# A change to a kernel

A Trainium2 kernel in raw Bass for eight cores. Each change is traced through the code before it is run; then its result is given, and at the end why.

## The inputs

From the reference program:

~~~python
D_MODEL = 1024
BATCH = 1
SEQ = 1024
DEPTH = 1
CHUNK = 64
Q_BLOCK = 128
HEAD_DIM = 64
N_SB_HEADS = 8
N_FOX_HEADS = 8
SB_WIDTH = N_SB_HEADS * HEAD_DIM
FOX_WIDTH = N_FOX_HEADS * HEAD_DIM
N_BRANCHES = 2
D_FF = 2816
CONV_WIDTH = 3
EPS = 1e-6
OFF_SB = 0
OFF_FOX = OFF_SB + 3 * SB_WIDTH
OFF_FORGET = OFF_FOX + 3 * FOX_WIDTH
OFF_GATE = OFF_FORGET + N_FOX_HEADS
IN_COLS = OFF_GATE + N_BRANCHES * D_MODEL
kernel_name = "hybrid_stickbreak_fox_convffn"
_drawn_inputs = setup_inputs
def setup_inputs(seed: int = 0) -> dict:
    key = jax.random.key(seed)
    ks = jax.random.split(key, 16)
    nrm = lambda k, shape, fan_in: jax.random.normal(k, shape, jnp.float32) * fan_in ** -0.5
    gain = lambda k, shape: 1.0 + 0.1 * jax.random.normal(k, shape, jnp.float32)
    return {
        "x": jax.random.normal(ks[0], (BATCH, SEQ, D_MODEL), jnp.float32),
        "g_mix": gain(ks[1], (DEPTH, D_MODEL)),
        "w_in": nrm(ks[2], (DEPTH, D_MODEL, IN_COLS), D_MODEL),
        "b_forget": jax.random.uniform(ks[3], (DEPTH, N_FOX_HEADS), jnp.float32, 1.0, 5.0),
        "b_gate": 0.01 * jax.random.normal(ks[4], (DEPTH, N_BRANCHES * D_MODEL), jnp.float32),
        "g_q": gain(ks[5], (DEPTH, HEAD_DIM)),
        "g_k": gain(ks[6], (DEPTH, HEAD_DIM)),
        "w_o_sb": nrm(ks[7], (DEPTH, SB_WIDTH, D_MODEL), SB_WIDTH),
        "w_o_fox": nrm(ks[8], (DEPTH, FOX_WIDTH, D_MODEL), FOX_WIDTH),
        "w_out": nrm(ks[9], (DEPTH, D_MODEL, D_MODEL), D_MODEL),
        "g_ffn": gain(ks[10], (DEPTH, D_MODEL)),
        "w_up": nrm(ks[11], (DEPTH, D_MODEL, 2 * D_FF), D_MODEL),
        "conv_w": nrm(ks[12], (DEPTH, CONV_WIDTH, 2 * D_FF), CONV_WIDTH),
        "conv_b": 0.01 * jax.random.normal(ks[13], (DEPTH, 2 * D_FF), jnp.float32),
        "w_down": nrm(ks[14], (DEPTH, D_FF, D_MODEL), D_FF),
    }
def setup_inputs(seed=0):
    import zlib
    import numpy as np
    out = dict(_drawn_inputs(seed))
    spreads = {}
    factors = {'b_gate': 25.936, 'g_q': 3.476, 'g_k': 3.37, 'conv_b': 8.0}
    for name, (base, spread) in spreads.items():
        noise = np.random.default_rng([zlib.crc32(name.encode()), seed]).standard_normal(out[name].shape)
        drawn = base * np.exp(spread * noise) if base else spread * noise
        out[name] = __import__('jax').numpy.asarray(drawn.astype(out[name].dtype))
    for name, factor in factors.items():
        out[name] = (out[name] * factor).astype(out[name].dtype)
    return out
~~~

## The kernel

This version passes the check below. Parts that the changes do not touch are left out, as marked.

~~~python
from contextlib import ExitStack
import concourse.bass as bass
from concourse import mybir
F32 = mybir.dt.float32
F32R = mybir.dt.float32r
ALU = mybir.AluOpType
ACT = mybir.ActivationFunctionType
NCORES = 8
P = 128
S = 1024
D = 1024
H = 8
# ... lines 13 to 16 left out
KT = D // P
TB = S // P
HALF = 512
FT = FF // P
HALO = 2
T = P + HALO
OWN0 = S - T
PAIRS = H // 2
W = 1024
RAWS, LATE_RAWS, RING = 6, 2, 3
# ... lines 27 to 32 stand in the diff
C_CONV_B = 4 * KT + 6 * FT
C_GQ = C_CONV_B + 2 * FT
C_GK, C_BF, C_WF = C_GQ + 1, C_GQ + 2, C_GQ + 3
NCOLS = C_WF + KT * H
ORDER = [("v", SB, i) for i in range(4)]
ORDER += [("q", SB, p) for p in range(PAIRS - 1)]
for _p in range(PAIRS):
    ORDER += [("k", _p), ("q", FX, _p)] + [("q", SB, PAIRS - 1)] * (_p == 0)
ORDER += [("k", PAIRS)]
ORDER += [("v", FX, i) for i in range(4)]
for _p in range(3):
    ORDER += [("k", PAIRS + 1 + _p)] + [("gate", 3 * _p + j) for j in range(3)]
ORDER += [("gate", m) for m in range(9, 2 * KT)]
ORDER += [("branch", m) for m in range(KT)] + [("out", m) for m in range(KT)]
# ... lines 47 to 63 left out
    return ORDER[w][0] in ("q", "gate", "branch", "out", "up")
# ... lines 65 to 97 left out
def build(nc, xt, wall, cols_in, mats_in, hmask_in, pad_in, out):
    cum_dram = nc.dram_tensor("neg_cum_forget", (H, S), F32, kind="Internal").ap()
    with ExitStack() as ctx:
        def sb(name, shape, dt=F32):
            return ctx.enter_context(nc.sbuf_tensor(name, shape, dt))
        def ps(name):
            return ctx.enter_context(nc.psum_tensor(name, [P, 2 * HALF], F32))
        def sem(name):
            return ctx.enter_context(nc.semaphore(name))
# ... lines 107 to 113 left out
        kk = sb("k_split", [P, 4, S], F32R)
        prob_t = sb("prob", [P, 3 * S])
        prob_buf = [prob_t[:, S * j:S * j + S] for j in range(3)]
        pt_t = sb("prob_turned", [P, 2 * KT * T], F32R)
        pt = pt_t[:, 0:4 * HALF].rearrange("p (f k s t) -> p f k s t", f=2, k=4, s=2)
        q_t = sb("q_split", [P, 2 * KT * T], F32R)
        qhl = q_t[:].rearrange("p (m e s t) -> p m e s t", m=PAIRS, e=2, s=2)
        wf = pt_t[:, 0:5 * KT * H].rearrange("p (k r h) -> p k r h", k=KT, r=5)
        pth = sb("halo_prob_turned", [P, TB, 2, HALO * H], F32R)
        rms_t = sb("token_scale", [P, KT * T])
        rms = rms_t[:, 0:S]
        stage_t = sb("stage", [P, KT * T])
        stage = [stage_t[:, HALF * c:HALF * c + HALF] for c in range(2)]
        o_t = sb("attn_out", [P, KT * T])
        o_full = o_t[:].rearrange("p (k t) -> p k t", k=KT)
        cum_t = sb("cum", [P, KT * T])
        cum = cum_t[:, 0:S]
        qf_t = sb("q_full", [P, PAIRS * T])
        qf = qf_t[:].rearrange("p (m t) -> p m t", m=PAIRS)
# ... lines 133 to 139 stand in the diff
        ident, head_ones = mats[:, 0, :], mats[:, 1, :]
        wf_full = cols[:, C_WF:C_WF + KT * H].rearrange("p (k h) -> p k h", k=KT).unsqueeze(2).broadcast_to([P, KT, 4, H])
        identr = sb("identr", [P, P], F32R)
        maskr = sb("maskr", [P, 2, P], F32R)
        hmask = sb("halo_mask", [2 * H, 2, T])
        ones = sb("ones", [P, P])
        small = sb("small", [P, 4 + TB + 4 * H])
        eps, gqs, rcol = small[:, 0:1], small[:, 1:2], small[:, 4:4 + TB]
        row_max, den, rden = (small[:, 12 + 9 * j:21 + 9 * j] for j in range(3))
        gates_by = [t.rearrange("p (m b t) -> p m b t", m=n, b=2)[:, j] for t, n in (
            (prob_t[:, 3 * S - 6 * T:3 * S], 3), (qf_t[:], 2), (rms_t[:, 0:6 * T], 3)) for j in range(n)]
        gates = [gates_by[m // 2][:, m % 2, :] for m in range(2 * KT)]
        mix = cum_t[:].rearrange("p (k t) -> p k t", k=KT)
        h2 = rms_t[:].rearrange("p (k t) -> p k t", k=KT)
        sq2 = [norm[:, T * j:T * j + T] for j in range(1, 4)]
        cum_halo = stage_t[0:2 * H, 0:S]
        act_t = v_t[:, 0:FT * 2 * P].rearrange("p (f s t) -> p f s t", f=FT, s=2)
        raw += [o_t[:, 0:W], cum_t[:, 0:W]]
        x_own = prob_t[:, 0:KT * T].rearrange("p (k t) -> p k t", k=KT)
        x2 = prob_t[:, KT * T:2 * KT * T].rearrange("p (k t) -> p k t", k=KT)
        y_tmp = [stage_t[:, 2 * T * j:2 * T * (j + 1)].rearrange("p (b t) -> p b t", b=2) for j in range(4)]
        u_full = [stage_t[:, 4 * T + 2 * T * j:4 * T + 2 * T * (j + 1)].rearrange("p (c t) -> p c t", c=2) for j in range(2)]
        r2 = norm[:, 0:T]
        u_conv_t = [prob_t[:, 2 * KT * T + 2 * P * j:2 * KT * T + 2 * P * (j + 1)].rearrange("p (c t) -> p c t", c=2) for j in range(2)]
        act_full = [otmp[:, P * j:P * j + P] for j in range(2)]
        out_t = o_t[:, 0:D]
# ... lines 166 to 174 stand in the diff
        out_bank = [trio[j][:, b, :] for j in (2, 0, 1) for b in range(2)]
        raw_in = [sem(f"raw_in{j}") for j in range(RAWS + LATE_RAWS)]
        w_high, low_v, low_g, w_used = sem("w_high"), sem("low_v"), sem("low_g"), sem("w_used")
        cols_sem, mats_sem, masks_sem, pad_sem = sem("cols_in"), sem("mats_in"), sem("masks_in"), sem("pad_in")
        ones_set, eps_set, gq_set = sem("ones_set"), sem("eps_set"), sem("gq_set")
        const_r, wf_high, wf_low = sem("const_r"), sem("wf_high"), sem("wf_low")
        squared, sq_added = sem("squared"), sem("sq_added")
        col_summed, row_summed, forget_done = sem("col_summed"), sem("row_summed"), sem("forget_done")
        col_ln, col_scale, row_ln, row_scale, own_scale = (sem(n) for n in ("col_ln", "col_scale", "row_ln", "row_scale", "own_sc"))
        v_done, v_high, v_low = sem("v_done"), sem("v_high"), sem("v_low")
        own_scaled, q_scaled, q_high, q_low = (sem(n) for n in ("own_scaled", "q_scaled", "q_high", "q_low"))
        q_sq, q_norm, q_ln, q_inv, q_normed = (sem(n) for n in ("q_sq", "q_norm", "q_ln", "q_inv", "q_normed"))
        f_crossed, f_summed, f_scaled, f_act, f_dve, cum_stored, cum_in, cum_halo_in = (sem(n) for n in (
            "f_crossed", "f_summed", "f_scaled", "f_act", "f_dve", "cum_stored", "cum_in", "cum_halo_in"))
        k_half, k_staged, k_sq, k_norm, k_ln, k_inv, k_normed, k_high, k_low = (sem(n) for n in (
            "k_half", "k_staged", "k_sq", "k_norm", "k_ln", "k_inv", "k_normed", "k_high", "k_low"))
        scored, halo_scored, score_free = sem("scored"), sem("halo_scored"), sem("score_free")
        absd, expd, lned, summed, scanned, sb_w = (sem(n) for n in ("absd", "expd", "lned", "summed", "scanned", "sb_w"))
# ... lines 193 to 199 stand in the diff
        y_mul, y_add = sem("y_mul"), sem("y_add")
        x_own_in, x2_done, x2_sq, ss_added, ss2, r2_ln, r2_done = (sem(n) for n in (
            "x_own_in", "x2_done", "x2_sq", "ss_added", "ss2", "r2_ln", "r2_done"))
        h2_done, u_normed = sem("h2_done"), sem("u_normed")
        u_tap2, u_tap1, u_conv, u_silu, a_full, a_high, a_low = (sem(n) for n in (
            "u_tap2", "u_tap1", "u_conv", "u_silu", "a_full", "a_high", "a_low"))
        half_done, out_copied, stored = sem("half_done"), [sem("out_copied0"), sem("out_copied1")], [sem("stored0"), sem("stored1")]
        def parts(w):
# ... lines 208 to 210 left out
            if kind == "keys":
                return kk[:, 2 * j, :], kk[:, 2 * j + 1, :]
# ... lines 213 to 217 left out
        def prob(a):
            return prob_buf[2 if a == SB_HALO else a % 2]
        def v_fx_bank(n):
            return turn_bank[1][n - 1] if n in (1, 2) else pjb[n % 2]
# ... lines 222 to 227 stand in the diff
            u = unit_index(a)
            return 2 * (u // 2 % 2) + u % 2
        def rows_of(a):
            lo, hi = slice(0, HD), slice(HD, P)
# ... lines 232 to 234 left out
        def _(sp):
# ... lines 236 to 254 left out
            sp.dma_start(o_t[0:H, 0:S], pad_in).then_inc(pad_sem, 16)
            for i in range(3, len(ITEMS)):
                if i == ITEM_OF_W[WIDX["k", 2]]:
                    sp.wait_ge(f_dve, 3)
                    sp.dma_start(cum_dram[:, :], cum[0:H, :]).then_inc(cum_stored, 16)
                if i == ITEM_OF_W[WIDX["out", 1]]:
                    sp.wait_ge(hq_picked, 2)
                    sp.dma_start(x_own, xt[:, :, OWN0:S].rearrange("k p t -> p k t")).then_inc(x_own_in, 16)
                load(i)
            sp.wait_ge(out_copied[1], 1)
            sp.dma_start(out[:, HALF:D], out_t[:, HALF:D]).then_inc(stored[1], 16)
            sp.wait_ge(stored[1], 16)
# ... lines 267 to 272 stand in the diff
            pool.tensor_copy(maskr[:], stage_t[:, 0:2 * P].rearrange("p (a b) -> p a b", a=2)).then_inc(const_r, 1)
            for kt in range(1, KT):
                pool.wait_ge(squared, kt + 1)
                if kt > 1:
# ... lines 277 to 287 stand in the diff
                i = ITEM_OF_W[w]
                pe.wait_ge(raw_in[RAW[i]], 16 * RAW_FILLS[i])
                for kt in kts:
                    if ready:
                        ready(kt)
                    mm = pe.matmul(o[:, 0:T], raw[RAW[i]][:, kt * P:(kt + 1) * P], moving[:, kt, :], start=kt == first, stop=kt == last)
                return mm
# ... lines 295 to 299 left out
            def v_sb(t, kts):
                for kt in kts:
                    hi, lo = (a[:, HALF * (kt % 2):HALF * (kt % 2) + HALF] for a in parts(kt // 2))
                    mm = v_step(v_bank[t], t, kt, hi, lo, kt == 0, kt == KT - 1)
                    if t == TB - 1 and kt % 2 == 1:
                        mm.then_inc(w_used, 1)
                return mm
            def forget(o, c):
                for kt in range(KT):
                    for part in range(2):
                        mm = pe.matmul(o[0:5 * H, :], wf[:, kt, :, :], xhl[:, kt, part, HALF * c:HALF * c + HALF],
                                       start=kt == 0 and part == 0, stop=kt == KT - 1 and part == 1)
                mm.then_inc(forget_done, 1)
# ... lines 313 to 316 left out
            def keys(p, c, kts):
                w = WIDX["k", p]
                split_ready(pe, w)
                hi, lo = (t.rearrange("p (k n) -> p k n", k=KT) for t in parts(w))
                for kt in kts:
                    xh, xl = (xhl[:, kt, s, HALF * c:HALF * c + HALF] for s in range(2))
                    pe.matmul(pjb[c], hi[:, kt, :], xh, start=kt == 0, stop=False)
                    pe.matmul(pjb[c], hi[:, kt, :], xl, start=False, stop=False)
                    mm = pe.matmul(pjb[c], lo[:, kt, :], xh, start=False, stop=kt == KT - 1)
                if kts[-1] == KT - 1:
                    mm.then_inc((k_half, w_used)[c], 1)
            def keys_norm(p, c):
                pe.wait_ge(k_sq, 2 * (p - PAIRS) + c + 1)
                pe.matmul(pjb[c], head_ones, norm[:, 0:HALF], start=True, stop=True).then_inc(k_norm, 1)
            def queries_norm():
                pe.wait_ge(q_sq, 1)
                pe.wait_ge(o_sum, 6)
                pe.wait_ge(h_sum, 1)
                pe.matmul(tp[:, 0:2 * T], head_ones, norm[:, 0:2 * T], start=True, stop=True)
                pe.matmul(pv[:, 0:2 * T], head_ones, norm[:, 2 * T:4 * T], start=True, stop=True).then_inc(q_norm, 1)
            def score(a):
# ... lines 338 to 340 left out
                group = 3 if br == FX else 2 if u == 2 * PAIRS - 2 or u == 2 * PAIRS - 1 else 1
                pe.wait_ge(q_high, group)
                pe.wait_ge(q_low, group)
                if a >= 2:
                    pe.wait_ge(score_free, a - 1)
                    pe.wait_ge(pt_high, 2 * u - 2)
                    pe.wait_ge(pt_low, 2 * u - 2)
                o = sc[a % 2]
                m, e = u % H // 2, u % 2
                for c in range(2):
                    keys_c = kk[:, k_slot(a), HALF * c:HALF * c + HALF]
                    pe.matmul(o[:, HALF * c:HALF * c + HALF], qhl[:, m, e, 0, HALO:T], keys_c, start=True, stop=False)
# ... lines 353 to 367 stand in the diff
                    score(a)
                score_halo(p)
            def weights_ready(a):
                if branch_of(a) == SB:
                    pe.wait_ge(sb_w, a + 1)
                else:
                    pe.wait_ge(fx_w, a - SB_HALO)
            def turn(a):
                weights_ready(a)
                for f in range(2):
                    for j in range(4):
                        mm = pe.transpose(turn_bank[a % 2][f][:, j * P:(j + 1) * P], prob(a)[:, (4 * f + j) * P:(4 * f + j + 1) * P], ident)
# ... lines 380 to 417 stand in the diff
                    mm.then_inc(hpv_done, 1)
            def halo_pick(br):
                pe.wait_ge(hq_act, br + 1)
# ... lines 421 to 427 stand in the diff
                w = WIDX["v", FX, 2 * hh]
                if n in (0, 3):
                    pe.wait_ge(k_ln, 1 if n == 0 else 2)
                elif n < 4:
                    pe.wait_ge(pt_high, 2 * H)
                    pe.wait_ge(pt_low, 2 * H)
                else:
                    pe.wait_ge(v_low, TB + (0 if n == 4 else n - 2) + 1)
                for kt in kts:
# ... lines 437 to 439 left out
                    mm = v_step(v_fx_bank(n)[:, 0:2 * P], t, kt, hi, lo, kt == 0, kt == KT - 1)
                    if t == TB - 1 and kt % 4 == 3:
                        mm.then_inc(w_used, 1)
                if t < TB - 1 and kts[-1] == KT - 1:
                    mm.then_inc(v_done, 1)
# ... lines 445 to 459 left out
            for kt in range(1, KT):
                pe.wait_ge(*low_done(ITEM_OF_X[kt]))
                split_ready(pe, kt // 2)
                for t in range(6):
                    mm = v_sb(t, [kt])
                    if kt == KT - 1:
                        mm.then_inc(v_done, 1)
            pe.wait_ge(sq_added, KT - 1)
            pe.wait_ge(ones_set, 1)
            for t in range(TB):
                mm = pe.matmul(pv[:, t:t + 1], prob_buf[2][:, t * P:(t + 1) * P], ones[:, 0:1], start=True, stop=True)
            mm.then_inc(col_summed, 1)
# ... lines 472 to 478 left out
            for c in range(2):
                mm = pe.matmul(sc[0][:, HALF * c:HALF * c + HALF], ones[:], prob_buf[2][:, HALF * c:HALF * c + HALF], start=True, stop=True)
            mm.then_inc(row_summed, 1)
# ... lines 482 to 486 left out
            for p in range(PAIRS):
                a, b = heads_of(p - 1)
                if p == 0:
                    pe.wait_ge(v_low, TB)
                else:
                    pe.wait_ge(q_scaled, Q_AT[FX, p - 1] + 1)
# ... lines 493 to 496 left out
                else:
                    pe.wait_ge(k_staged, 2 * p)
                    pe.wait_ge(q_scaled, Q_AT[SB, PAIRS - 1] + 1)
# ... lines 500 to 507 left out
                queries(FX, p)
                if p == 0:
                    pe.wait_ge(k_staged, 2)
                    queries(SB, PAIRS - 1)
# ... lines 512 to 518 left out
            keys(PAIRS, 0, range(KT))
            queries_norm()
            pe.wait_ge(k_staged, 2 * PAIRS)
            keys(PAIRS, 1, range(4))
# ... lines 523 to 531 stand in the diff
            keys_norm(PAIRS, 1)
            v_fx(0, range(4, KT))
            values(b)
            v_fx(1)
            v_fx(2)
            halo_weigh(SB)
            v_fx(3, range(4))
            halo_values(SB)
            v_fx(3, range(4, KT))
            v_fx(4)
            halo_pick(SB)
            v_fx(5)
            pe.wait_ge(v_low, TB + 3)
            score_pair(PAIRS)
            for n in range(6, 2 * TB):
                v_fx(n)
            for p in range(PAIRS + 1, 2 * PAIRS):
                a, b = heads_of(p - 1)
                g = 3 * (p - PAIRS - 1)
                if p == PAIRS + 1:
                    pe.wait_ge(v_low, 3 * TB - 1)
# ... lines 553 to 556 left out
                if p == PAIRS + 1:
                    pe.wait_ge(v_low, 3 * TB)
                else:
                    pe.wait_ge(g_scaled, g)
                keys(p, 1, range(4))
                keys_norm(p, 0)
                values(a)
                keys(p, 1, range(4, KT))
# ... lines 565 to 570 left out
                score_pair(p)
            a, b = heads_of(2 * PAIRS - 1)
            gate(9)
            gate(10)
# ... lines 575 to 581 stand in the diff
            gate(13)
            gate(14)
            halo_weigh(FX)
            gate(15)
            halo_values(FX)
            def branch(m, br):
# ... lines 588 to 590 left out
                elif m < 3:
                    pe.wait_ge(score_free, UNITS)
                    pe.wait_ge(pt_high, 4 * H)
                    pe.wait_ge(pt_low, 4 * H)
# ... lines 595 to 603 left out
            for m in range(KT):
                if m >= 3:
                    branch(m, SB)
                branch(m, FX).then_inc(w_used, 1)
# ... lines 608 to 626 left out
            def up(f, kts=range(KT)):
                for c in range(2):
# ... lines 629 to 637 left out
                    mm = plain(trio[f % 3][:, c, :], w, kts, h2, normed if f == 0 else None)
                    if kts[-1] == KT - 1:
                        mm.then_inc(w_used, 1)
            def down(f):
# ... lines 642 to 646 left out
                for c in range(2):
                    half = slice(HALF * c, HALF * c + HALF)
                    for s, t in ((0, hi), (0, lo), (1, hi)):
                        mm = pe.matmul(tv[:, half], act_t[:, f, s, :], t[:, half], start=False, stop=f == FT - 1 and s == 1)
# ... lines 651 to 667 left out
        def _(act):
# ... lines 669 to 697 left out
            def v_out(br, n):
                hh, t = divmod(n, TB)
                if br == SB:
# ... lines 701 to 704 left out
                    act.activation(v[:, t, :, 0, :], v_bank[t].rearrange("p (h d) -> p h d", h=H), ACT.Copy,
                                   scale=rcol[:, t:t + 1]).then_inc(v_high, 1)
# ... lines 707 to 709 left out
                else:
                    act.wait_ge(w_used, WIDX["v", FX, 2 * hh] + 2)
                act.wait_ge(hpv_done, 2)
                act.activation(v[:, t, 4 * hh:4 * hh + 4, 0, :], v_fx_bank(n)[:, 0:2 * P].rearrange("p (h d) -> p h d", h=4), ACT.Copy,
                               scale=rcol[:, t:t + 1]).then_inc(v_high, 1)
            def q_out(group):
                br, first, end = Q_GROUPS[group]
                if br == SB:
                    act.wait_ge(q_scaled, Q_AT[SB, end - 1] + 1)
                else:
                    act.wait_ge(q_normed, 1)
                    act.wait_ge(halo_scored, PAIRS)
# ... lines 722 to 725 left out
            def k_out(p, c):
                if p < PAIRS:
                    act.wait_ge(k_staged, 2 * p + c + 1)
                else:
                    act.wait_ge(k_normed, 2 * (p - PAIRS) + c + 1)
                if p >= 2:
                    act.wait_ge(halo_scored, p - 1)
# ... lines 733 to 736 left out
            def k_square(p, c):
# ... lines 738 to 740 left out
                if n:
                    act.wait_ge(k_normed, n)
                act.activation(norm[:, 0:HALF], stage[c], ACT.Square).then_inc(k_sq, 1)
            def k_inverse(p, c):
                n = 2 * (p - PAIRS) + c
                act.wait_ge(k_norm, n + 1)
                act.activation(norm[:, 0:HALF], pjb[c], ACT.Ln, scale=1.0 / HD, bias=eps).then_inc(k_ln, 1)
                act.wait_ge(k_ln, n + 1)
                act.activation(norm[:, 0:HALF], norm[:, 0:HALF], ACT.Exp, scale=-0.5).then_inc(k_inv, 1)
            def sb_exp(a):
                rows = slice(0, 2 * H if a == SB_HALO else P)
                if a == SB_HALO:
                    act.wait_ge(h_masked, 1)
                else:
# ... lines 755 to 761 stand in the diff
                rows = slice(0, 2 * H if a == SB_HALO else P)
                act.wait_ge(expd, a + 1)
                act.activation(prob(a)[rows, :], prob(a)[rows, :], ACT.Ln, bias=1.0).then_inc(lned, 1)
            def sb_end(a):
                rows = slice(0, 2 * H if a == SB_HALO else P)
                act.wait_ge(score_free, a + 1)
                act.activation(prob(a)[rows, :], prob(a)[rows, :], ACT.Exp).then_inc(sb_w, 1)
            def load_cum(x):
                act.wait_ge(cum_stored, 16)
                if x < H:
                    act.wait_ge(score_free, SB_HALO + 1 + x)
                    act.dma_start(cum, cum_dram[x:x + 1, :].to_broadcast([P, S])).then_inc(cum_in, 16)
                else:
                    act.wait_ge(k_low, 4 * PAIRS)
                    for k in range(HALO):
                        act.dma_start(cum_halo[H * k:H * k + H, :], cum_dram[:, :]).then_inc(cum_halo_in, 16)
            def fx_weights(a):
                x = a - SB_HALO - 1
                rows = slice(0, 2 * H if a == FX_HALO else P)
                act.wait_ge(score_free, a + 1)
                act.activation(prob(a)[rows, :], prob(a)[rows, :], ACT.Exp, scale=-1.0, bias=row_max[rows, x:x + 1],
                               accum_out=den[rows, x:x + 1]).then_inc(fx_exp, 1)
                if x + 1 < H:
                    load_cum(x + 1)
            def turn_out(a):
                for f in range(2):
# ... lines 788 to 791 left out
                    act.activation(pt[:, f, :, 0, :], turn_bank[a % 2][f].rearrange("p (k t) -> p k t", k=4), ACT.Copy).then_inc(pt_high, 1)
            def half_sum(a):
                u = unit_index(a)
                own, other = rows_of(a)
# ... lines 796 to 802 stand in the diff
                    act.wait_ge(hpv_done, 2 * br)
                tph = tp[:, 0:TB * 2 * H].rearrange("p (t r) -> p t r", t=TB)
                act.activation(pth[:, :, 0, :], tph, ACT.Copy).then_inc(hp_high, 1)
            def halo_copy(br):
                act.wait_ge(hpv_done, 2 * br + 1)
                act.activation(prob((SB_HALO, FX_HALO)[br])[0:4 * H, 0:HALF], tp[0:4 * H, :], ACT.Copy).then_inc(hq_act, 1)
            def halo_out(br):
# ... lines 810 to 816 stand in the diff
            act.wait_ge(cols_sem, 16)
            act.wait_ge(eps_set, 1)
            high_to(2)
            act.activation(wf[:, :, 0:4, :], wf_full, ACT.Copy).then_inc(wf_high, 1)
            high_to(13)
            act.wait_ge(col_summed, 1)
            act.activation(rcol, pv[:, 0:TB], ACT.Ln, scale=1.0 / D, bias=eps).then_inc(col_ln, 1)
            act.wait_ge(col_ln, 1)
            act.activation(rcol, rcol, ACT.Exp, scale=-0.5).then_inc(col_scale, 1)
            act.wait_ge(col_scale, 1)
            for t in range(TB - 1):
                v_out(SB, t)
            v_out(SB, TB - 1)
            act.wait_ge(row_summed, 1)
            act.activation(rms, sc[0][:], ACT.Ln, scale=1.0 / D, bias=eps).then_inc(row_ln, 1)
            act.wait_ge(row_ln, 1)
            act.activation(rms, rms, ACT.Exp, scale=-0.5).then_inc(row_scale, 1)
            high_through("k", 0)
            for c in range(2):
                act.wait_ge(forget_done, c + 1)
                act.activation(prob_buf[2][0:H, HALF * c:HALF * c + HALF], (pv, pjb[1])[c][4 * H:5 * H, :], ACT.Copy).then_inc(f_crossed, 1)
            act.wait_ge(f_scaled, 2)
            act.activation(prob_buf[2][0:H, :], prob_buf[2][0:H, :], ACT.Identity, bias=cols[0:H, C_BF:C_BF + 1]).then_inc(f_act, 1)
            act.wait_ge(f_act, 1)
            act.activation(cum[0:H, :], prob_buf[2][0:H, :], ACT.Abs).then_inc(f_act, 1)
            act.wait_ge(f_act, 2)
            act.activation(cum[0:H, :], cum[0:H, :], ACT.Exp, scale=-1.0).then_inc(f_act, 1)
            q_out(0)
            act.wait_ge(f_act, 3)
            act.activation(cum[0:H, :], cum[0:H, :], ACT.Ln, bias=1.0).then_inc(f_act, 1)
# ... lines 847 to 864 left out
                turn_out(b)
                if p == 1:
                    q_out(1)
            a, b = heads_of(PAIRS - 1)
# ... lines 869 to 874 stand in the diff
            sb_ln(b)
            high_through("v", FX, 1)
            sb_end(a)
            act.wait_ge(q_norm, 1)
            act.activation(norm[:, 0:2 * T], tp[:, 0:2 * T], ACT.Ln, scale=1.0 / HD, bias=eps)
            act.activation(norm[:, 2 * T:4 * T], pv[:, 0:2 * T], ACT.Ln, scale=1.0 / HD, bias=eps).then_inc(q_ln, 1)
            act.wait_ge(q_ln, 1)
            act.activation(norm[:], norm[:], ACT.Exp, scale=-0.5).then_inc(q_inv, 1)
# ... lines 883 to 886 left out
            sb_exp(SB_HALO)
# ... lines 888 to 923 left out
                half_sum(b)
                k_out(p, 1)
                if p + 1 < 2 * PAIRS:
                    high_through("k", p + 1)
# ... lines 928 to 933 stand in the diff
            turn_out(b)
            fx_weights(FX_HALO)
            act.preload_act_table_set("sigmoid_and_others")
            half_sum(b)
            def sigmoid(m):
                n = CB_GATE + KT * (m % 2) + m // 2
                act.wait_ge(g_scaled, m + 1)
                act.activation(gates[m], gates[m], ACT.Sigmoid, bias=cols[:, n:n + 1]).then_inc(g_sig, 1)
            halo_weights(FX)
            for m in range(6):
                sigmoid(m)
            halo_copy(FX)
            for m in range(6, 12):
                sigmoid(m)
            halo_out(FX)
# ... lines 949 to 951 left out
            def channels_out(m):
                act.wait_ge(x2_done, m + 1)
                act.activation(h2[:, m, :], x2[:, m, :], ACT.Copy, scale=cols[:, CG_FFN + m:CG_FFN + m + 1]).then_inc(h2_done, 1)
# ... lines 955 to 960 left out
            act.activation(r2, out_bank[0][:, 0:T], ACT.Ln, scale=1.0 / D, bias=eps).then_inc(r2_ln, 1)
            act.wait_ge(r2_ln, 1)
            act.activation(r2, r2, ACT.Exp, scale=-0.5).then_inc(r2_done, 1)
            def conv_start(f):
# ... lines 965 to 967 left out
                for c in range(2):
                    n = c * FT + f
                    act.activation(u_conv_t[f % 2][:, c, :], u_full[f % 2][:, c, HALO:T], ACT.Identity,
                                   scale=cols[:, C_TAP[2] + n:C_TAP[2] + n + 1], bias=cols[:, C_CONV_B + n:C_CONV_B + n + 1]).then_inc(u_tap2, 1)
# ... lines 972 to 974 left out
            def act_out(f):
                act.wait_ge(a_full, f + 1)
                act.activation(act_t[:, f, 0, :], act_full[f % 2], ACT.Copy).then_inc(a_high, 1)
# ... lines 978 to 997 left out
        def _(dve):
            low_at = [0]
            def low_to(n):
                for i in range(low_at[0], n):
# ... lines 1002 to 1006 left out
                    if kind == "x":
                        dve.scalar_tensor_tensor(out=xhl[:, w, 1, :], in0=t, scalar=cols[:, CG_MIX + w:CG_MIX + w + 1],
                                                 in1=xhl[:, w, 0, :].bitcast(F32), op0=ALU.mult, op1=ALU.subtract).then_inc(low_v, 1)
                    else:
                        hi, lo = parts(w)
                        dve.tensor_tensor(lo, t, hi.bitcast(F32), ALU.subtract).then_inc(low_v, 1)
# ... lines 1013 to 1015 left out
            def v_out(br, n):
# ... lines 1017 to 1019 left out
                dve.wait_ge(v_high, n + 1 + (TB if br == FX else 0))
                dve.scalar_tensor_tensor(out=v[:, t, h, 1, :], in0=src.rearrange("p (h d) -> p h d", d=HD), scalar=rcol[:, t:t + 1],
                                         in1=v[:, t, h, 0, :].bitcast(F32), op0=ALU.mult, op1=ALU.subtract).then_inc(v_low, 1)
            def q_full(br, p):
                dve.wait_ge(w_used, WIDX["q", br, p] + 1)
                if br == FX:
                    dve.wait_ge(q_low, 1 if p < PAIRS - 1 else 2)
                dve.scalar_tensor_tensor(out=qf[:, p, :], in0=q_bank[br][p][:, 0:T], scalar=HD ** -0.5 if br == SB else 1.0, in1=rown[:],
                                         op0=ALU.mult, op1=ALU.mult).then_inc(q_scaled, 1)
            def q_out(group):
# ... lines 1030 to 1035 left out
                d.then_inc(q_low, 1)
            def k_full(p, c):
# ... lines 1038 to 1041 left out
                dve.tensor_tensor(stage[c], pjb[c], rms[:, HALF * c:HALF * c + HALF], ALU.mult).then_inc(k_staged, 1)
            def k_normal(p, c):
                n = 2 * (p - PAIRS) + c + 1
                dve.wait_ge(k_inv, n)
                dve.scalar_tensor_tensor(out=stage[c], in0=stage[c], scalar=cols[:, C_GK:C_GK + 1], in1=norm[:, 0:HALF],
                                         op0=ALU.mult, op1=ALU.mult).then_inc(k_normed, 1)
            def k_out(p, c):
                dve.wait_ge(k_high, 2 * p + c + 1)
                for a in heads_of(p):
                    own, other = rows_of(a)
                    half = slice(HALF * c, HALF * c + HALF)
                    d = dve.tensor_tensor(kk[other, k_slot(a), half], stage[c][own, :], kk[own, k_slot(a), half].bitcast(F32), ALU.subtract)
# ... lines 1054 to 1060 stand in the diff
                dve.tensor_tensor_scan(pr[:, ::-1], pr[:, ::-1], pr[:, ::-1], 0.0, ALU.add, ALU.bypass).then_inc(scanned, 1)
            def sb_log(a):
# ... lines 1063 to 1069 stand in the diff
                if a == FX_HALO:
                    dve.wait_ge(h_masked, 2)
                    dve.wait_ge(cum_halo_in, 16 * HALO)
                    bias = cum_halo
                else:
                    dve.wait_ge(scored, unit_index(a) + 1)
# ... lines 1076 to 1082 stand in the diff
                rows = slice(0, 2 * H if a == FX_HALO else P)
                dve.wait_ge(fx_exp, x + 1)
                dve.reciprocal(rden[rows, x:x + 1], den[rows, x:x + 1]).then_inc(inv_den, 1)
                dve.wait_ge(inv_den, x + 1)
                dve.tensor_scalar(prob(a)[rows, :], prob(a)[rows, :], rden[rows, x:x + 1], None, ALU.mult).then_inc(fx_w, 1)
            def turn_out(a):
                for f in range(2):
                    dve.wait_ge(pt_high, 2 * unit_index(a) + f + 1)
                    dve.tensor_tensor(pt[:, f, :, 1, :], turn_bank[a % 2][f].rearrange("p (k t) -> p k t", k=4), pt[:, f, :, 0, :].bitcast(F32),
                                      ALU.subtract).then_inc(pt_low, 1)
            def head_out(a):
# ... lines 1094 to 1116 stand in the diff
            def halo_weights(br):
                dve.wait_ge(hp_high, br + 1)
                tph = tp[:, 0:TB * 2 * H].rearrange("p (t r) -> p t r", t=TB)
                dve.tensor_tensor(pth[:, :, 1, :], tph, pth[:, :, 0, :].bitcast(F32), ALU.subtract).then_inc(hp_low, 1)
            def halo_copy(br):
# ... lines 1122 to 1128 stand in the diff
                dve.wait_ge(h_osum, 2 * br + 2)
                dve.tensor_tensor(o_full[:, 4 * br:4 * br + 4, 0:HALO], otmp_h[:, :, 0:HALO], otmp_h[:, :, HALO:2 * HALO], ALU.add).then_inc(h_odone, 1)
            def gate(m):
                dve.wait_ge(w_used, WIDX["gate", m] + 1)
# ... lines 1133 to 1140 left out
            dve.tensor_tensor(wf[:, :, 4, :], wf_full[:, :, 0, :], wf[:, :, 0, :].bitcast(F32), ALU.subtract).then_inc(wf_low, 1)
# ... lines 1142 to 1146 left out
            dve.tensor_copy(rown[:], rms[:, OWN0:S]).then_inc(own_scale, 1)
# ... lines 1148 to 1150 left out
            for c in range(2):
                dve.wait_ge(f_crossed, c + 1)
                logits = prob_buf[2][0:H, HALF * c:HALF * c + HALF]
                dve.tensor_tensor(logits, (pv, pjb[1])[c][0:H, :], logits, ALU.add).then_inc(f_summed, 1)
                dve.wait_ge(f_summed, c + 1)
                dve.tensor_tensor(logits, logits, rms[0:H, HALF * c:HALF * c + HALF], ALU.mult).then_inc(f_scaled, 1)
# ... lines 1157 to 1169 left out
            dve.tensor_tensor_scan(cum[0:H, :], cum[0:H, :], prob_buf[2][0:H, :], 0.0, ALU.add, ALU.subtract).then_inc(f_dve, 1)
# ... lines 1171 to 1246 left out
                head_out(b)
                k_out(p, 1)
                gate(g + 1)
                gate(g + 2)
# ... lines 1251 to 1263 stand in the diff
            turn_out(b)
            fx_weights(FX_HALO)
            gate(12)
            head_out(b)
            gate(13)
            halo_weights(FX)
            gate(14)
            gate(15)
            halo_copy(FX)
            halo_out(FX)
            for m in range(KT):
# ... lines 1275 to 1279 left out
                dve.tensor_tensor(mix[:, m, :], t[:, 0, :], t[:, 1, :], ALU.add).then_inc(y_add, 1)
            dve.wait_ge(x_own_in, 16)
            def square_sum(m):
                dve.wait_ge(x2_sq, m + 1)
                if m:
                    if m > 1:
                        dve.wait_ge(ss_added, m - 1)
                    dve.tensor_tensor(sq2[2], sq2[2] if m > 1 else sq2[0], sq2[m % 2], ALU.add).then_inc(ss_added, 1)
            for m in range(KT):
                dve.wait_ge(w_used, WIDX["out", m] + 1)
                dve.tensor_tensor(x2[:, m, :], out_bank[m % 6][:, 0:T], x_own[:, m, :], ALU.add).then_inc(x2_done, 1)
# ... lines 1291 to 1300 left out
            def act_low(f):
                dve.wait_ge(a_high, f + 1)
                dve.tensor_tensor(act_t[:, f, 1, :], act_full[f % 2], act_t[:, f, 0, :].bitcast(F32), ALU.subtract).then_inc(a_low, 1)
# ... lines 1304 to 1400 left out
~~~

## The check

Each version is built for the chip and then run in the instruction-level simulator with its race detector on. The run must end, and the outputs must be finite and agree with the reference within bounds. A version can fail by a data race, a semaphore race, a deadlock, NaN or inf, wrong values, a read of memory that it has not written, or a refusal by the build. The simulator fills memory that was never written with NaN and refuses most reads of bytes that still belong to an earlier tile.

## Change 1, to the kernel above

~~~diff
--- before.py
+++ after.py
@@ -27,6 +27,7 @@
 SB, FX = 0, 1
 UNITS = 2 * (H + 1)
 SB_HALO, FX_HALO = H, 2 * H + 1
+HALO_AT = 72
 DOWN_LAG, TAIL_LEAD = 4, 8
 CG_MIX, CG_FFN, CB_GATE = 0, KT, 2 * KT
 C_TAP = [4 * KT + 2 * FT * j for j in range(3)]
@@ -133,7 +134,7 @@
         norm = sb("norm", [P, PAIRS * T])
         otmp = sb("otmp", [P, 2 * P])
         otmp_h = sb("otmp_halo", [P, PAIRS, 2 * HALO])
-        hsum = sb("halo_scores", [P, TB, 2 * H])
+        halo_q = sb("halo_queries", [P, 2, HALO_AT + P], F32R)
         rown = sb("own_scale", [P, T])
         cols = sb("cols", [P, NCOLS])
         mats = sb("mats", [P, 2, P])
@@ -166,9 +167,11 @@
         pj, sc, tv = ps("project"), [ps("scores0"), ps("scores1")], ps("turn_and_values")
         pjb = [pj[:, 0:HALF], pj[:, HALF:]]
         tp, pv = tv[:, 0:HALF], tv[:, HALF:]
-        halo_ps = pv[:, 256:512].rearrange("p (h t s k) -> p h t s k", h=H, t=TB, s=2)
         turn_bank = [[t[:, 0:HALF], t[:, HALF:]] for t in sc]
-        values_bank = [pv, tp]
+        values_bank = [pv[:, 0:2 * P], pv[:, 2 * P:4 * P]]
+        halo_ps = tp
+        halo_low = [prob_t[:, 2 * S:2 * S + HALF], norm[:, 0:HALF]]
+        halo_z = [cum_t[0:2 * H, 0:S], sc[FX_HALO % 2][0:2 * H, :]]
         v_bank = [pjb[0], pjb[1], sc[0][:, 0:HALF], sc[0][:, HALF:], sc[1][:, 0:HALF], sc[1][:, HALF:], tp, pjb[0]]
         q_bank = {SB: [sc[1][:, 0:HALF], sc[1][:, HALF:], tp, pjb[1]], FX: [pjb[0]] * PAIRS}
         trio = [t[:].rearrange("p (b n) -> p b n", b=2) for t in (pj, sc[0], sc[1])]
@@ -193,7 +196,7 @@
         fx_exp, inv_den, fx_w = sem("fx_exp"), sem("inv_den"), sem("fx_w")
         turned, pt_high, pt_low, pv_used = sem("turned"), sem("pt_high"), sem("pt_low"), sem("pv_used")
         half_out, o_sum, o_done = sem("half_out"), sem("o_sum"), sem("o_done")
-        h_copied, h_sum, h_turned, h_masked = sem("h_copied"), sem("h_sum"), sem("h_turned"), sem("h_masked")
+        halo_q_in, h_low, h_sum, h_masked = sem("halo_q_in"), sem("h_low"), sem("h_sum"), sem("h_masked")
         hp_turned, hp_high, hp_low, hpv_done, hq_act, hq_dve, hq_picked, h_half, h_osum, h_odone = (sem(n) for n in (
             "hp_turned", "hp_high", "hp_low", "hpv_done", "hq_act", "hq_dve", "hq_picked", "h_half", "h_osum", "h_odone"))
         g_scaled, g_sig = sem("g_scaled"), sem("g_sig")
@@ -222,6 +225,10 @@
         def heads_of(p):
             a = 2 * p if p < PAIRS else 2 * p + 1
             return a, a + 1
+        def scores_of(a):
+            return halo_z[(SB_HALO, FX_HALO).index(a)] if a in (SB_HALO, FX_HALO) else sc[a % 2][:]
+        def halo_picked():
+            return tp[:, 0:H * 33].rearrange("p (m e x) -> p m e x", e=2, x=33)[:, :, :, 0:32:8]
         def branch_of(a):
             return SB if a <= SB_HALO else FX
         def k_slot(a):
@@ -267,6 +274,7 @@
         @block.gpsimd
         def _(pool):
             pool.memset(ones[:], 1.0).then_inc(ones_set, 1)
+            pool.memset(halo_q[:].bitcast(F32), 0.0)
             pool.wait_ge(mats_sem, 16)
             pool.tensor_copy(identr[:], ident).then_inc(const_r, 1)
             pool.wait_ge(masks_sem, 32)
@@ -277,11 +285,23 @@
                     pool.wait_ge(sq_added, kt - 1)
                 other = prob_buf[0] if kt == 1 else prob_buf[2]
                 pool.tensor_tensor(prob_buf[2], other, prob_buf[kt % 2], ALU.add).then_inc(sq_added, 1)
+            def halo_queries(p):
+                pool.wait_ge(q_low, 3 if p >= PAIRS else 2 if p == PAIRS - 1 else 1)
+                if p:
+                    pool.wait_ge(halo_scored, p)
+                for e in range(2):
+                    at = halo_q[:, e, HALO_AT:HALO_AT + 64].rearrange("p (s k n) -> p s k n", s=2, n=8)[:, :, 0:HALO, 0]
+                    o = pool.tensor_copy(at, qhl[:, p % PAIRS, e, :, 0:HALO].bitcast(F32))
+                o.then_inc(halo_q_in, 1)
             for i, (kind, w) in enumerate(ITEMS):
                 if splitter(i) == "pool":
                     hi, lo = parts(w)
+                    if ORDER[w][0] == "k" and ORDER[w][1] != PAIRS:
+                        halo_queries(ORDER[w][1] - 1)
                     pool.wait_ge(w_high, HIGH_COUNT[i])
                     pool.tensor_tensor(lo, raw[RAW[i]], hi.bitcast(F32), ALU.subtract).then_inc(low_g, 1)
+                    if ORDER[w] in (("k", PAIRS - 1), ("k", 2 * PAIRS - 1)):
+                        halo_queries(ORDER[w][1])
         @block.tensor
         def _(pe):
             def plain(o, w, kts, moving, ready=None, first=0, last=KT - 1):
@@ -353,15 +373,15 @@
                     pe.matmul(o[:, HALF * c:HALF * c + HALF], qhl[:, m, e, 1, HALO:T], keys_c, start=False, stop=c == 0)
                 pe.matmul(o[:, S - P:S], identr[:], maskr[:, br, :], start=False, stop=True).then_inc(scored, 1)
             def score_halo(p):
-                if p:
-                    pe.wait_ge(o_sum, 2 * p - 1)
+                pe.wait_ge(halo_q_in, p + 1)
                 if p == PAIRS:
                     pe.wait_ge(h_osum, 2)
                 for a in heads_of(p):
                     h = unit_index(a) % H
-                    for t in range(TB):
-                        mm = pe.matmul(halo_ps[:, h, t, :, :], kk[:, k_slot(a), t * P:(t + 1) * P],
-                                       qhl[:, h // 2, h % 2, :, 0:HALO], start=True, stop=True)
+                    for c in range(2):
+                        at = HALO_AT - 64 * c - h
+                        mm = pe.matmul(halo_ps, halo_q[:, h % 2, at:at + P], kk[:, k_slot(a), HALF * c:HALF * c + HALF],
+                                       start=h == 0 and c == 0, stop=h == H - 1 and c == 1)
                 mm.then_inc(halo_scored, 1)
             def score_pair(p):
                 for a in heads_of(p):
@@ -380,38 +400,27 @@
                     mm.then_inc(turned, 1)
             def values(a):
                 u = unit_index(a)
-                if u >= 2:
-                    pe.wait_ge(o_sum, u - 1)
-                if u % H == H - 2:
-                    pe.wait_ge(h_sum, u // H + 1)
+                if u:
+                    pe.wait_ge(o_sum, u)
                 if u in (H - 2, H - 1):
                     pe.wait_ge(q_ln, 1)
                 for f in range(2):
                     pe.wait_ge(pt_high, 2 * u + f + 1)
                     pe.wait_ge(pt_low, 2 * u + f + 1)
                     for j in range(4):
-                        mm = pe.matmul(values_bank[u % 2][:, 0:2 * P], v[:, 4 * f + j, u % H, :, :], pt[:, f, j, :, :],
+                        mm = pe.matmul(values_bank[u % 2], v[:, 4 * f + j, u % H, :, :], pt[:, f, j, :, :],
                                        start=f == 0 and j == 0, stop=f == 1 and j == 3)
                     mm.then_inc(pv_used, 1)
-            def halo_turn(br):
-                a = (SB_HALO, FX_HALO)[br]
-                pe.wait_ge(h_sum, br + 1)
-                pe.wait_ge(score_free, a - 1)
-                pe.wait_ge(pt_high, 2 * H * (br + 1) - 2)
-                pe.wait_ge(pt_low, 2 * H * (br + 1) - 2)
-                for t in range(TB):
-                    mm = pe.transpose(sc[a % 2][0:2 * H, t * P:(t + 1) * P], hsum[:, t, :], ident)
-                mm.then_inc(h_turned, 1)
             def halo_weigh(br):
                 a = (SB_HALO, FX_HALO)[br]
                 weights_ready(a)
-                pe.wait_ge(o_sum, H * (br + 1))
                 for t in range(TB):
                     mm = pe.transpose(tp[:, 2 * H * t:2 * H * (t + 1)], prob(a)[0:2 * H, t * P:(t + 1) * P], ident[0:2 * H, 0:2 * H])
                 mm.then_inc(hp_turned, 1)
             def halo_values(br):
                 pe.wait_ge(hp_high, br + 1)
                 pe.wait_ge(hp_low, br + 1)
+                pe.wait_ge(o_sum, H * (br + 1))
                 for c, bank in enumerate((tp, pv)):
                     for t in range(TB):
                         mm = pe.matmul(bank[0:4 * H, :], pth[:, t, :, :], v[:, t, 4 * c:4 * c + 4, :, :], start=t == 0, stop=t == TB - 1)
@@ -421,7 +430,7 @@
                 pe.wait_ge(hq_dve, br + 1)
                 hq = prob((SB_HALO, FX_HALO)[br])
                 for h in range(H):
-                    mm = pe.matmul(tp[:, 4 * h:4 * h + 4], hq[0:4 * H, P * h:P * h + P], ident[0:4 * H, h:4 * H:H], start=True, stop=True)
+                    mm = pe.transpose(tp[:, 4 * H * h:4 * H * (h + 1)], hq[0:4 * H, P * h:P * h + P], ident[0:4 * H, 0:4 * H])
                 mm.then_inc(hq_picked, 1)
             def v_fx(n, kts=range(KT)):
                 hh, t = divmod(n, TB)
@@ -523,9 +532,7 @@
             turn(a)
             keys(PAIRS, 1, range(4, 6))
             keys_norm(PAIRS, 0)
-            keys(PAIRS, 1, range(6, 7))
-            halo_turn(SB)
-            keys(PAIRS, 1, range(7, KT))
+            keys(PAIRS, 1, range(6, KT))
             values(a)
             turn(b)
             v_fx(0, range(4))
@@ -575,7 +582,6 @@
             turn(a)
             gate(11)
             values(a)
-            halo_turn(FX)
             turn(b)
             gate(12)
             values(b)
@@ -755,7 +761,7 @@
                     act.wait_ge(scored, a + 1)
                     if a >= 2:
                         act.wait_ge(turned, 2 * a - 2)
-                act.activation(prob(a)[rows, :], sc[a % 2][rows, :], ACT.Abs).then_inc(absd, 1)
+                act.activation(prob(a)[rows, :], scores_of(a), ACT.Abs).then_inc(absd, 1)
                 act.wait_ge(absd, a + 1)
                 act.activation(prob(a)[rows, :], prob(a)[rows, :], ACT.Exp, scale=-1.0).then_inc(expd, 1)
             def sb_ln(a):
@@ -796,7 +802,14 @@
                 act.wait_ge(pv_used, 2 * u + 2)
                 if u >= 2:
                     act.wait_ge(o_done, u - 1)
-                act.activation(otmp[own, :], values_bank[u % 2][other, 0:2 * P], ACT.Copy).then_inc(half_out, 1)
+                act.activation(otmp[own, :], values_bank[u % 2][other, :], ACT.Copy).then_inc(half_out, 1)
+            def halo_lows(br):
+                act.wait_ge(halo_scored, PAIRS * (br + 1))
+                if br:
+                    act.wait_ge(k_normed, 2 * PAIRS)
+                for at in (4 * H, 12 * H):
+                    o = act.activation(halo_low[br][at - 4 * H:at - 2 * H, :], halo_ps[at:at + 2 * H, :], ACT.Copy)
+                o.then_inc(h_low, 1)
             def halo_weights(br):
                 act.wait_ge(hp_turned, br + 1)
                 if br:
@@ -810,7 +823,7 @@
                 act.wait_ge(hq_picked, br + 1)
                 if br:
                     act.wait_ge(h_odone, br)
-                pvh = tp[:, 0:4 * H].rearrange("p (m e c) -> p m e c", e=2, c=4)
+                pvh = halo_picked()
                 act.activation(otmp_h[0:HD, :, :], pvh[HD:P, :, 0, :], ACT.Copy)
                 act.activation(otmp_h[HD:P, :, :], pvh[0:HD, :, 1, :], ACT.Copy).then_inc(h_half, 1)
             act.preload_act_table_set("natural_log_exp_and_others")
@@ -869,6 +882,7 @@
             sb_exp(a)
             sb_ln(a)
             half_sum(a - 1)
+            halo_lows(SB)
             act.wait_ge(q_scaled, 2 * PAIRS)
             act.activation(norm[:], qf_t[:], ACT.Square).then_inc(q_sq, 1)
             sb_exp(b)
@@ -928,6 +942,7 @@
             a, b = heads_of(2 * PAIRS - 1)
             load_cum(H)
             fx_weights(a)
+            halo_lows(FX)
             turn_out(a)
             fx_weights(b)
             half_sum(a)
@@ -1054,7 +1069,7 @@
                 d.then_inc(k_low, 1)
             def sb_sum(a):
                 rows = slice(0, 2 * H if a == SB_HALO else P)
-                pr, s = prob(a)[rows, :], sc[a % 2][rows, :]
+                pr, s = prob(a)[rows, :], scores_of(a)
                 dve.wait_ge(lned, a + 1)
                 dve.scalar_tensor_tensor(out=pr, in0=s, scalar=0.0, in1=pr, op0=ALU.max, op1=ALU.add).then_inc(summed, 1)
                 dve.wait_ge(summed, a + 1)
@@ -1063,7 +1078,7 @@
                 rows = slice(0, 2 * H if a == SB_HALO else P)
                 pr = prob(a)[rows, :]
                 dve.wait_ge(scanned, a + 1)
-                dve.tensor_tensor(pr, sc[a % 2][rows, :], pr, ALU.subtract).then_inc(score_free, 1)
+                dve.tensor_tensor(pr, scores_of(a), pr, ALU.subtract).then_inc(score_free, 1)
             def fx_bias(a):
                 x = a - SB_HALO - 1
                 rows = slice(0, 2 * H if a == FX_HALO else P)
@@ -1076,7 +1091,7 @@
                     dve.wait_ge(cum_in, 16 * (x + 1))
                     bias = cum
                 dve.wait_ge(turned, 2 * unit_index(a - 2 if a != SB_HALO + 2 else a - 4) + 2)
-                dve.tensor_tensor_reduce(out=prob(a)[rows, :], in0=sc[a % 2][rows, :], in1=bias[rows, :], scale=-1.0, scalar=3.0e38,
+                dve.tensor_tensor_reduce(out=prob(a)[rows, :], in0=scores_of(a), in1=bias[rows, :], scale=-1.0, scalar=3.0e38,
                                          op0=ALU.add, op1=ALU.min, accum_out=row_max[rows, x:x + 1]).then_inc(score_free, 1)
             def fx_weights(a):
                 x = a - SB_HALO - 1
@@ -1094,23 +1109,22 @@
                 u = unit_index(a)
                 own = rows_of(a)[0]
                 dve.wait_ge(half_out, u + 1)
-                dve.tensor_tensor(otmp[own, :], values_bank[u % 2][own, 0:2 * P], otmp[own, :], ALU.add).then_inc(o_sum, 1)
+                dve.tensor_tensor(otmp[own, :], values_bank[u % 2][own, :], otmp[own, :], ALU.add).then_inc(o_sum, 1)
                 dve.wait_ge(o_sum, u + 1)
                 dve.tensor_tensor(o_full[own, u // 2, HALO:T], otmp[own, 0:P], otmp[own, P:2 * P], ALU.add).then_inc(o_done, 1)
             def halo_sum(br):
-                dve.wait_ge(halo_scored, PAIRS * (br + 1))
+                dve.wait_ge(h_low, br + 1)
                 if br:
-                    dve.wait_ge(h_turned, 1)
-                for k in range(HALO):
-                    dve.tensor_copy(hsum[:, :, H * k:H * k + H], halo_ps[:, :, :, 0, k].rearrange("p h t -> p t h")).then_inc(h_copied, 1)
-                dve.wait_ge(h_copied, HALO * (br + 1))
-                for k in range(HALO):
-                    d = dve.tensor_tensor(hsum[:, :, H * k:H * k + H], halo_ps[:, :, :, 1, k].rearrange("p h t -> p t h"),
-                                          hsum[:, :, H * k:H * k + H], ALU.add)
+                    dve.wait_ge(pt_high, 4 * H - 2)
+                else:
+                    dve.wait_ge(cum_stored, 16)
+                for c in range(2):
+                    rows = slice(64 * c, 64 * c + 2 * H)
+                    d = dve.tensor_tensor(halo_z[br][:, HALF * c:HALF * c + HALF], halo_ps[rows, :], halo_low[br][rows, :], ALU.add)
                 d.then_inc(h_sum, 1)
             def halo_mask(br):
-                s = sc[(SB_HALO, FX_HALO)[br] % 2][0:2 * H, OWN0:S]
-                dve.wait_ge(h_turned, br + 1)
+                s = halo_z[br][:, OWN0:S]
+                dve.wait_ge(h_sum, br + 1)
                 dve.wait_ge(masks_sem, 32)
                 dve.tensor_tensor(s, s, hmask[:, br, :], ALU.add).then_inc(h_masked, 1)
                 dve.wait_ge(h_masked, br + 1)
@@ -1122,7 +1136,7 @@
                 dve.wait_ge(hpv_done, 2 * br + 2)
                 dve.tensor_copy(prob((SB_HALO, FX_HALO)[br])[0:4 * H, HALF:S], pv[0:4 * H, :]).then_inc(hq_dve, 1)
             def halo_out(br):
-                pvh = tp[:, 0:4 * H].rearrange("p (m e c) -> p m e c", e=2, c=4)
+                pvh = halo_picked()
                 dve.wait_ge(h_half, br + 1)
                 dve.tensor_tensor(otmp_h[0:HD, :, :], pvh[0:HD, :, 0, :], otmp_h[0:HD, :, :], ALU.add).then_inc(h_osum, 1)
                 dve.tensor_tensor(otmp_h[HD:P, :, :], pvh[HD:P, :, 1, :], otmp_h[HD:P, :, :], ALU.add).then_inc(h_osum, 1)
@@ -1251,13 +1265,13 @@
             a, b = heads_of(2 * PAIRS - 1)
             fx_bias(a)
             fx_weights(a)
-            halo_sum(FX)
             gate(9)
             fx_bias(b)
             turn_out(a)
             gate(10)
             fx_weights(b)
             head_out(a)
+            halo_sum(FX)
             halo_mask(FX)
             fx_bias(FX_HALO)
             gate(11)
~~~

### Trace

1. The diff in order.
 - `HALO_AT = 72`; `hsum` goes and `halo_q` [P, 2, 200] F32R comes.
 - `values_bank` becomes two halves of the `pv` bank; `halo_ps` becomes all of `tp`. `halo_low` lies in `prob_buf[2]` and `norm`; `halo_z` lies in `cum_t[0:16]` and `sc[1][0:16]`.
 - Semaphores `h_copied` and `h_turned` give way to `halo_q_in` and `h_low`. `scores_of` and `halo_picked` are added.
 - Pool: a memset and `halo_queries`.
 - PE: new `score_halo`, tighter `values`, no `halo_turn`, a moved `o_sum` wait, transposes in `halo_pick`.
 - ACT: `halo_lows`, called twice. DVE: `halo_sum` rewritten and its FX call moved; `halo_mask` waits on `h_sum`.

2. Space and shapes. `hsum` took 512 B and `halo_q` takes 1600 B, so growth is 1088 B per partition. The destination `rearrange("p (s k n) -> p s k n", s=2, n=8)[:, :, 0:HALO, 0]` over columns 72 to 135 names 72, 80, 104, 112, shape [P, 2, 2]. The source `qhl[:, p % PAIRS, e, :, 0:HALO]` has the same shape.

3. Score rows. `at = HALO_AT - 64 * c - h` puts column 72+32s+8k at output row 64c+32s+8k+h. Head 0, c=0 reads columns 72 to 199, and rows 0, 8, 32, 40 are filled. Head 3, c=1 has at=5, giving rows 67, 75, 99, 107. Head 7, c=1 has at=1, and column 112 lands on row 111. Every other column is zero from the memset, so other rows gain zero. The memset and copies are Pool instructions on the same partitions, with Pool's own `pool.wait_ge(sq_added, kt - 1)` between them, which counts a Pool add issued after the memset, and the PE waits on `halo_q_in`.

4. Does the accumulation survive from pair 0 to pair 3? `start` is set only at h=0, c=0. The Trainium skill's PSUM page says a first matmul clears bits over its bank, so another group in `tp` would break it. `values` now uses only `pv`, a different bank. `q_bank[SB][2]` is `tp`, but `halo_queries(0)` waits `q_low` 1, after that query group is scaled. `v_bank[6]` is covered by `pe.wait_ge(v_low, TB)`. `queries_norm` writes `tp` after `h_sum` 1. For FX, `score_halo(4)` waits `h_osum` 2, after both readers of the SB pick. The printed writers leave the group intact.

5. Two value units share one bank. Could unit u collide with the readers of u-1? `pe.wait_ge(o_sum, u)` covers the DVE read of u-1, which itself follows `half_out` from ACT. At u=1 the wait is 1, at u=8 it is 8, at u=15 it is 15. At the end PE `values(b)` needs `head_out(a)`; DVE reaches it after `fx_weights(b)`, and ACT runs `half_sum(a)` before `turn_out(b)`. No cycle appears there.

6. SB halo sums. ACT copies rows 32:48 and 96:112 into rows 0:16 and 64:80 of `prob_buf[2]`; DVE adds rows 0:16 and 64:80 of `tp` into the halves of `cum_t[0:16]`. Each add has one PSUM input. `cum_stored` 16 ends the store that reads `cum`. `sb_exp(SB_HALO)` overwrites `prob_buf[2]` only after `h_masked` 1. `load_cum(0)` waits `score_free` 9, the last read of `halo_z[0]`. In `sb_sum` and `halo_mask` both SBUF inputs start at partition 0, the same quadrant.

7. FX halo sums. `norm` is free at `k_normed` 8, which ACT waits for. `sc[1]` held unit 14's turned weights; DVE waits `pt_high` 30, and its own `turn_out(a)` is covered by `dve.wait_ge(half_out, u + 1)` in the `head_out(a)` just before, since PE's `values(a)` waits `pt_low` 30 and ACT's `half_sum(a)` follows it. `turn(b)` uses `sc[0]`. The banks of `gate` are left out. DVE may write fp32 to PSUM. `fx_bias` then takes one PSUM input, after `h_masked` 2.

8. Is the query lifetime closed? Pool overwrites `halo_q` for p after `halo_scored` p. ACT replaces SB queries with FX ones only after `act.wait_ge(halo_scored, PAIRS)`, which implies Pool's fourth copy. FX copies wait `q_low` 3. Nothing is overwritten early.

9. Pool's trips: item k1 calls 0, k2 calls 1, k3 calls 2 then 3, k5 calls 4, k6 calls 5, k7 calls 6 then 7: eight increments, matching `halo_q_in` p+1. This needs k1 to k3 and k5 to k7 on Pool and k0 elsewhere; `splitter` is left out. `halo_queries(3)` waits `halo_scored` 3, from pair 2, ahead of pair 3's scores.

10. Can Pool reach k5 in time? `score_pair(PAIRS)` needs `halo_q_in` 5, and PE issues `v_fx(7)`, which releases the first FX value weights, only afterwards. If Pool also splits the fourth FX value weight, and that split must reuse a ring slot of the first, Pool sits before k5 and a cycle closes. `RING` is 3, but the placement in `parts` and the splitter's choice are left out, so the cycle is possible and not shown.

11. Pick. `halo_values` keeps the `o_sum` wait before it writes `pv`; `halo_weigh` touches only `tp`, free through `sb_w` or `fx_w`. Transposes put 32 rows at 32h; the wanted columns are 32h+h+16s+8k = 33h+8j. The view with x=33 and `0:32:8` gives exactly those, up to 231+24=255, inside the 256 written. The order (s, k) matches `otmp_h[..., 0:HALO]` plus `HALO:2*HALO`.

12. SB order. ACT `halo_lows(SB)` follows `half_sum(5)`, which needs `values(5)`; PE issues that before `queries_norm`, which awaits `h_sum` 1. DVE's position of `halo_sum(SB)` is left out; its new source `h_low` needs nothing printed that comes after `queries_norm`.

13. Weighing. Row arithmetic, lifetimes and bank sharing close on printed lines. The one open suspicion is a hang in step 10, resting on unseen assignments. The riskiest new access, the long accumulation in `tp`, is closed by `pe.wait_ge(h_sum, 1)` and `pe.wait_ge(h_osum, 2)`. The forecast is a pass, with deadlock as the leading alternative.

Verdict before the run: it passes the check (chance of passing: 60 in 100).

### Result

The version passed the check. It also gave the right result on a Trainium2 chip.

## Why change 1 passed

A near version failed with a data race:

~~~text
PsumBankConflict: PSUM bank conflict (core 0): PE WRITE(turn_and_values) and the earlier Activation READ(turn_and_values) both use PSUM bank 7, partitions 64-95, and nothing orders them: the earlier instruction is Activation instruction #148 and engine PE is only synchronized with Activation instructions through #143.
Prior Instruction I-3671 : ACT Activation wait:S[o_done]>=5 out=[dt.float32@otmp_set:[[256, 64], [1, 256]]] in=[dt.float32@turn_and_values_set+66048:[[1024, 64], [1, 256]], 0, 1, 0] func=ActivationFunctionType.Copy  update:S[half_out]++1
[cut]
~~~

From that version to this one:

~~~diff
--- before.py
+++ after.py
@@ -401,6 +401,6 @@
             def values(a):
                 u = unit_index(a)
-                if u >= 2:
-                    pe.wait_ge(o_sum, u - 1)
+                if u:
+                    pe.wait_ge(o_sum, u)
                 if u in (H - 2, H - 1):
                     pe.wait_ge(q_ln, 1)
~~~

The change puts both `values_bank` entries into halves of the `pv` bank, where the earlier version used `[pv, tp]`. Consecutive value units therefore share one PSUM bank, although their columns are disjoint. The Trainium skill's PSUM page says two engines collide by bank and quadrant, whatever the columns. The easiest break is thus PE starting unit u in `values` while unit u-1 is still being read.

`pe.wait_ge(o_sum, u)` prevents it. The u-th `o_sum` increment comes from `head_out` of unit u-1, whose add reads `values_bank` after `dve.wait_ge(half_out, u + 1)` (there `u` is the unit being read), so both the ACT read in `half_sum` and the DVE read are finished.

The near version kept `pe.wait_ge(o_sum, u - 1)`, which covers only unit u-2. Its message names the result: an ACT Copy that waits `o_done` 5, so unit 6 in `half_sum`, reads 64 partitions by 256 columns of `turn_and_values`, and a PE write in bank 7, partitions 64-95, is unordered with it. The PE instruction is not printed, but the wait in `values` is all that differs between the two versions, and the first write it guards after unit 6 is unit 7's matmul, which with the old wait needs only `o_sum` 6, already given by unit 5.

The trace in hindsight. The forecast was right. Step 5 decided it: it saw that units share a bank and tied the `o_sum` wait to both readers, ACT through `half_out`. Its counts, "at u=8 it is 8, at u=15 it is 15", are right, and step 7's "`norm` is free at `k_normed` 8" states the needed count correctly too, 2 * 4. No step's reading of the code is false, but step 13 overstates: it says that bank sharing closes on printed lines and that step 10 is the one open point, while step 7 had left the banks of `gate` open and step 9 the Pool assignment. Step 10 rested on the left-out `splitter` and `parts`; the pass settles that no cycle closes there. The reliance on hidden Pool assignment in step 9 and on the unprinted `gate` banks in step 7 is settled likewise for the simulator, and the stated correct chip run agrees.

To carry over. When two PSUM outputs are moved into one bank, check that the writer's wait covers every engine's reads of the immediately preceding unit, since disjoint columns do not separate them.
